# A change to a kernel

A Trainium2 kernel in Tile. Each change is traced through the code before it is run; then its result is given, and at the end why.

## The inputs

From the reference program:

~~~python
D_MODEL = 2048
BATCH = 1
SEQ = 256
DEPTH = 1
N_MIXERS = 3
PLE_DIM = 256
NORM_EPS = 1e-6
NEG_INF = -1e30
TINY = 1e-30
Q_BLOCK = 128
N_BUCKETS = 32
BUCKET_MAX_DIST = 2048
N_BIAS_HEADS = 16
LRU_WIDTH = D_MODEL
LRU_BLOCKS = 8
LRU_BLOCK_W = LRU_WIDTH // LRU_BLOCKS
CONV_W = 4
LRU_C = 8.0
DIL_PATTERNS = ((128, 1), (512, 4), (2048, 16))
N_DIL = len(DIL_PATTERNS)
DIL_HEADS = 16
DIL_HEAD_DIM = 64
DIL_WIDTH = DIL_HEADS * DIL_HEAD_DIM
DIL_IN_COLS = N_DIL * 3 * DIL_WIDTH + DIL_WIDTH
NSA_HEADS = 16
NSA_KV_GROUPS = 4
NSA_REP = NSA_HEADS // NSA_KV_GROUPS
NSA_HEAD_DIM = 128
NSA_WIDTH = NSA_HEADS * NSA_HEAD_DIM
NSA_KV_WIDTH = NSA_KV_GROUPS * NSA_HEAD_DIM
CMP_BLOCK = 32
CMP_STRIDE = 16
CMP_HIDDEN = 512
SEL_BLOCK = 64
SEL_TOPK = 16
WIN = 512
SEL_QCHUNK = 16
FORCE_BONUS = 1e4
NSA_SPLITS = (NSA_WIDTH,) + (NSA_KV_WIDTH,) * 6 + (3 * NSA_HEADS, NSA_WIDTH)
NSA_IN_COLS = sum(NSA_SPLITS)
CTX_LEN = 256
GRID_W = 64
D_CONV = D_MODEL // 2
CONV_WIDTH = 31
def setup_inputs(seed=0):
    out = dict(first_inputs(seed))
    for name, value in second_inputs(seed + 1).items():
        if name != "x":
            out[name + "_2"] = value
    return out
def setup_inputs(seed=0):
    import zlib
    import numpy as np
    out = dict(_drawn_inputs(seed))
    spreads = {}
    factors = {'a_b_r': 23.717,
     'a_b_i': 8.0,
     'ctx_2': 8.0,
     'c_ctx_2': 8.0,
     'b_mod_2': 2.765,
     'norm_pre_mix_2': 4.624,
     'norm_post_mix_2': 6.061,
     'norm_pre_mlp_2': 5.13,
     'norm_post_mlp_2': 6.042,
     'conv_dw_b_2': 42.97,
     'conv_ln_g_2': 52.377,
     'conv_ln_b_2': 200.0,
     'hgrn_lb_logits_2': 8.0,
     'hgrn_norm_g_2': 7.763}
    for name, (base, spread) in spreads.items():
        noise = np.random.default_rng([zlib.crc32(name.encode()), seed]).standard_normal(out[name].shape)
        drawn = base * np.exp(spread * noise) if base else spread * noise
        out[name] = jnp.asarray(drawn.astype(out[name].dtype))
    for name, factor in factors.items():
        out[name] = (out[name] * factor).astype(out[name].dtype)
    return out
~~~

## The kernel

This version passes the check below.

~~~python
from contextlib import ExitStack
import numpy as np
import concourse.bass as bass
import concourse.tile as tile
from concourse import mybir
from concourse._compat import with_exitstack
F32 = mybir.dt.float32
F32R = mybir.dt.float32r
BF16 = mybir.dt.bfloat16
U8 = mybir.dt.uint8
AF = mybir.ActivationFunctionType
OP = mybir.AluOpType
P = 128
T = 256
KT = 16
EPS = 1e-6
SCRATCH = {"res_d": (P, KT, T), "pp_d": (P, KT, T), "sil_d": (2, 2048)}
PRM = {}
def _prm_layout():
    off = 0
    for name, n in (
        ("norm_pre", 16), ("norm_post", 16), ("conv_w", 64), ("conv_b", 16),
        ("b_r", 16), ("b_i", 16), ("lam", 16), ("b_mod", 96),
        ("pre_mix", 16), ("post_mix", 16), ("pre_mlp", 16), ("post_mlp", 16),
        ("dw_w", 31 * 8), ("dw_b", 8), ("ln_g", 8), ("ln_b", 8),
        ("lb", 32), ("hg", 8),
    ):
        PRM[name] = (off, off + n)
        off += n
    return off
NPRM = _prm_layout()
class Bg:
    def __init__(self):
        self.q = []
    def add(self, gen):
        self.q.append(gen)
        return gen
    def run(self, budget):
        while self.q and budget > 0:
            try:
                budget -= next(self.q[0])
            except StopIteration:
                self.q.pop(0)
    def finish(self, gen):
        while gen in self.q:
            try:
                next(self.q[0])
            except StopIteration:
                self.q.pop(0)
@with_exitstack
def mixer_pair_kernel(ctx: ExitStack, tc: tile.TileContext, a):
    nc = tc.nc
    act, tt, ts, stt = nc.scalar.activation, nc.vector.tensor_tensor, nc.vector.tensor_scalar, nc.vector.scalar_tensor_tensor
    def pool(name, **kw):
        return ctx.enter_context(tc.tile_pool(name=name, **kw))
    class Scope:
        def __init__(self, name, side="left"):
            self.cm = tc.tile_pool(name=name, bufs=1, side=side)
            self.pool = self.cm.__enter__()
        def close(self):
            self.cm.__exit__(None, None, None)
    consts = pool("consts", bufs=1)
    wts = pool("wts", bufs=1)
    big = pool("big", bufs=1)
    scr = pool("scr", bufs=1)
    psum = pool("psum", bufs=1, space=bass.MemoryType.PSUM)
    def bank(tag="mm", bufs=4):
        return psum.tile([P, 512], F32, name="ps_" + tag, tag=tag, bufs=bufs)
    def s256(bufs=4):
        return scr.tile([P, T], F32, name="s256", tag="s256", bufs=bufs)
    def s512(bufs=2):
        return scr.tile([P, 512], F32, name="s512", tag="s512", bufs=bufs)
    prm = consts.tile([P, NPRM], F32, name="prm")
    ident = consts.tile([P, P], F32, name="ident")
    ones = consts.tile([P, P], F32, name="ones")
    nc.vector.memset(ones, 1.0)
    zer = consts.tile([P, T], F32, name="zer")
    nc.vector.memset(zer, 0.0)
    epsc = consts.tile([P, 1], F32, name="epsc")
    nc.vector.memset(epsc, EPS)
    def col(name, i=0, n=1):
        o = PRM[name][0] + i
        return prm[:, o:o + n]
    def derived(name, n):
        return consts.tile([P, n], F32, name=name)
    def fetch(src, halves=2):
        w = wts.tile([P, 1024 * halves], F32, name="w", tag="w", bufs=3)
        nc.sync.dma_start(w, src)
        H, L = [], []
        for i in range(halves):
            h = wts.tile([P, 1024], F32R, name="wh", tag="wh", bufs=4)
            l = wts.tile([P, 1024], F32R, name="wl", tag="wl", bufs=4)
            ws = w[:, i * 1024:(i + 1) * 1024]
            act(h, ws, AF.Copy)
            tt(l, ws, h.bitcast(F32), op=OP.subtract)
            H.append(h)
            L.append(l)
        return H, L
    def mm(out, HL, xs, ktn=KT, koff=0, woff=0):
        H, L = HL
        xh, xl = xs
        for k in range(ktn):
            b = woff + k
            hh = H[b // 8][:, (b % 8) * P:(b % 8 + 1) * P]
            ll = L[b // 8][:, (b % 8) * P:(b % 8 + 1) * P]
            nc.tensor.matmul(out, hh, xh[:, koff + k, :], start=k == 0, stop=False)
            nc.tensor.matmul(out, hh, xl[:, koff + k, :], start=False, stop=False)
            nc.tensor.matmul(out, ll, xh[:, koff + k, :], start=False, stop=k == ktn - 1)
    def mm_group(srcs, outs, xs, prepare=None):
        def part(q):
            HL = []
            for i in range(2):
                w = wts.tile([P, 1024], F32, name="w", tag="w", bufs=3)
                for j in range(2):
                    nc.sync.dma_start(w[:, j * 512:(j + 1) * 512], srcs[2 * i + j][:, q * 512:(q + 1) * 512])
                h = wts.tile([P, 1024], F32R, name="wh", tag="wh", bufs=4)
                l = wts.tile([P, 1024], F32R, name="wl", tag="wl", bufs=4)
                act(h, w, AF.Copy)
                tt(l, w, h.bitcast(F32), op=OP.subtract)
                HL.append((h, l))
            return HL
        parts = [part(0), part(1)]
        for q in range(4):
            if prepare is not None:
                prepare(q)
            for k in range(4 * q, 4 * q + 4):
                for m in range(4):
                    h, l = parts[q][m // 2]
                    c = slice((m % 2) * 512 + (k % 4) * P, (m % 2) * 512 + (k % 4 + 1) * P)
                    n = xs[0].shape[2]
                    nc.tensor.matmul(outs[m][:, :n], h[:, c], xs[0][:, k, :], start=k == 0, stop=False)
                    nc.tensor.matmul(outs[m][:, :n], h[:, c], xs[1][:, k, :], start=False, stop=False)
                    nc.tensor.matmul(outs[m][:, :n], l[:, c], xs[0][:, k, :], start=False, stop=k == KT - 1)
            if q + 2 < 4:
                parts.append(part(q + 2))
    def group_banks():
        return [bank(), bank(), bank("sc", 2), bank("sc", 2)]
    def pair(tag, n=KT, w=T):
        return (big.tile([P, n, w], F32R, name=tag + "h", tag=tag + "h"),
                big.tile([P, n, w], F32R, name=tag + "l", tag=tag + "l"))
    def split(hl, k, src):
        act(hl[0][:, k, :], src, AF.Copy)
        tt(hl[1][:, k, :], src, hl[0][:, k, :].bitcast(F32), op=OP.subtract)
    def newton(r, sq, v):
        nc.vector.reciprocal(r, sq)
        tt(sq, r, r, op=OP.mult)
        tt(sq, sq, v, op=OP.mult)
        stt(r, sq, -3.0, r, op0=OP.add, op1=OP.mult)
    def rstd(sqs, n):
        ps = bank("aux", 2)
        for h in range(2):
            for i, s in enumerate(sqs):
                nc.tensor.matmul(ps[:, h:h + 1], s[:, h * P:(h + 1) * P], ones[:, 0:1],
                                 start=i == 0, stop=i == len(sqs) - 1)
        sm = scr.tile([P, 8], F32, name="n_c", tag="n_c", bufs=2)
        sq, v, r = sm[:, 0:2], sm[:, 2:4], sm[:, 4:6]
        act(sq, ps[:, 0:2], AF.Sqrt, scale=1.0 / n, bias=epsc)
        ts(v, ps[:, 0:2], 1.0 / n, EPS, op0=OP.mult, op1=OP.add)
        newton(r, sq, v)
        out = bank("aux", 2)
        for h in range(2):
            nc.tensor.matmul(out[:, h * P:(h + 1) * P], r[:, h:h + 1].to_broadcast([P, P]), ident, start=True, stop=True)
        return out[:, :T]
    def rstd_wide(sq_, n):
        ps = bank("aux", 2)
        nc.tensor.matmul(ps, ones, sq_, start=True, stop=True)
        sq = s512()
        v = scr.tile([P, 512], F32, name="n_v", tag="n_v", bufs=1)
        r = scr.tile([P, 512], F32, name="n_r", tag="n_r", bufs=1)
        act(sq, ps, AF.Sqrt, scale=1.0 / n, bias=epsc)
        ts(v, ps, 1.0 / n, EPS, op0=OP.mult, op1=OP.add)
        newton(r, sq, v)
        return r
    class SqAcc:
        def __init__(self):
            self.acc = scr.tile([P, T], F32, name="sqacc", tag="sqacc", bufs=2)
            self.n = 0
            self.last = None
        def add(self, src):
            if self.n == 0:
                act(self.acc, src, AF.Square)
            else:
                self.flush()
                self.last = s256()
                act(self.last, src, AF.Square)
            self.n += 1
        def flush(self):
            if self.last is not None:
                tt(self.acc, self.acc, self.last, op=OP.add)
                self.last = None
        def parts(self):
            self.flush()
            return [self.acc]
    bg = Bg()
    rsc = Scope("res")
    res = rsc.pool.tile([P, KT, T], F32, name="res")
    plp = Scope("ple0")
    pt = s512().rearrange("p (k t) -> p k t", k=2)
    nc.sync.dma_start(pt, a["p"])
    pth = plp.pool.tile([P, 2, T], F32R, name="pth")
    ptl = plp.pool.tile([P, 2, T], F32R, name="ptl")
    act(pth, pt, AF.Copy)
    tt(ptl, pt, pth.bitcast(F32), op=OP.subtract)
    pp = plp.pool.tile([P, KT, T], F32, name="pp")
    for u in range(2):
        HL = fetch(a["ple_w_proj"][u])
        if u == 0:
            for i in range(4):
                nc.sync.dma_start(res[:, 4 * i:4 * i + 4, :], a["x"][:, 4 * i:4 * i + 4, :])
            nc.sync.dma_start(prm, a["prm"])
            nc.sync.dma_start(ident, a["ident"])
        for m in range(8):
            ps = bank()
            mm(ps[:, :T], HL, (pth, ptl), ktn=2, woff=2 * m)
            act(pp[:, 8 * u + m, :], ps[:, :T], AF.Copy, scale=0.5)
    nc.sync.dma_start(a["pp_d"], pp)
    plp.close()
    gpre = derived("gpre", 16)
    ts(gpre, col("norm_pre", 0, 16), -0.5, None, op0=OP.mult)
    gpost = derived("gpost", 16)
    ts(gpost, col("norm_post", 0, 16), -0.5, None, op0=OP.mult)
    sq = SqAcc()
    for k in range(KT):
        sq.add(res[:, k, :])
    r2 = rstd(sq.parts(), 2048)
    U = pair("A")
    def u_tiles(q):
        for k in range(4 * q, 4 * q + 4):
            t = s256()
            stt(t, res[:, k, :], gpre[:, k:k + 1], r2, op0=OP.mult, op1=OP.mult)
            split(U, k, t)
    sp4 = derived("sp4", 16)
    sn4 = derived("sn4", 16)
    hbr = derived("hbr", 16)
    hbi = derived("hbi", 16)
    def lru_params():
        e = derived("sp_e", 16)
        s = derived("sp_s", 16)
        s2 = derived("sp_s2", 16)
        lam = col("lam", 0, 16)
        ts(s, lam, -1.0, None, op0=OP.mult)
        tt(e, s, lam, op=OP.min)
        act(e, e, AF.Exp)
        ts(sp4, s, 0.0, None, op0=OP.max)
        ts(s, e, 2.0, None, op0=OP.add)
        nc.vector.reciprocal(s2, s)
        tt(s, e, s2, op=OP.mult)
        tt(s2, s, s, op=OP.mult)
        ts(e, s2, 1.0 / 17, 1.0 / 15, op0=OP.mult, op1=OP.add)
        for d in (13, 11, 9, 7, 5, 3, 1):
            tt(e, e, s2, op=OP.mult)
            ts(e, e, 1.0 / d, None, op0=OP.add)
        tt(e, e, s, op=OP.mult)
        stt(sp4, e, 2.0, sp4, op0=OP.mult, op1=OP.add)
        ts(sp4, sp4, 4.0, None, op0=OP.mult)
        ts(sn4, sp4, -1.0, None, op0=OP.mult)
        ts(hbr, col("b_r", 0, 16), 0.5, None, op0=OP.mult)
        ts(hbi, col("b_i", 0, 16), 0.5, None, op0=OP.mult)
    lru_params()
    mod = derived("mod", 96)
    modc = derived("modc", 32)
    parts = derived("parts", 2 * 128)
    def silu_rows():
        t = scr.tile([16, 2, P], F32, name="sil", tag="sil")
        for i, n in enumerate(("c", "c_ctx")):
            nc.sync.dma_start(t[:, i, :], a[n].rearrange("(k p) -> k p", p=P))
        th = scr.tile([16, 2, P], F32, name="silt", tag="silt")
        act(th, t, AF.Tanh, scale=0.5)
        ts(th, th, 0.5, 0.5, op0=OP.mult, op1=OP.add)
        tt(t, t, th, op=OP.mult)
        for i in range(2):
            nc.sync.dma_start(a["sil_d"][i].rearrange("(k p) -> k p", p=P), t[:, i, :])
    def dots(js, jx, pl, bufs=2):
        for i in range(2):
            rows = {}
            for s_, jj in ((0, js), (1, jx)):
                if jj:
                    rows[s_] = pl.tile([P, 1024], F32, name="row", tag=f"row{s_}", bufs=1)
                    src = a["sil_d"][s_, i * 1024:(i + 1) * 1024]
                    nc.sync.dma_start(rows[s_], bass.AP(tensor=src.tensor, offset=src.offset, ap=[[0, P], [1, 1024]]))
            for j in sorted(set(js) | set(jx)):
                w = pl.tile([P, 1024], F32, name="wm", tag="wm", bufs=bufs)
                nc.sync.dma_start(w, a["w_mod"][j][:, i * 1024:(i + 1) * 1024])
                for s_, jj in ((0, js), (1, jx)):
                    if j in jj:
                        junk = pl.tile([P, 1024], BF16, name="junk", tag="junk", bufs=1)
                        o = i * 128 + s_ * 96 + j
                        stt(junk, w, 1.0, rows[s_], op0=OP.mult, op1=OP.mult, accum_out=parts[:, o:o + 1])
                        yield 1150
        for s_, jj, dst in ((0, js, mod), (1, jx, modc)):
            if jj:
                lo, n = jj[0], len(jj)
                o = s_ * 96 + lo
                tt(dst[:, lo:lo + n], parts[:, o:o + n], parts[:, 128 + o:128 + o + n], op=OP.add)
                tt(dst[:, lo:lo + n], dst[:, lo:lo + n], col("b_mod", lo, n), op=OP.add)
    silu_rows()
    ph = Scope("mod1", "right")
    mod_gen = bg.add(dots(range(32), range(16), ph.pool))
    lru = Scope("lru")
    Y = pair("B")
    XB, XC, AA, BT, HH = {}, {}, {}, {}, {}
    def xb_units(j, pss=None):
        xbp = lru.pool.tile([P, 2, T + 4], F32, name="xbp", tag="xbp", bufs=1)
        nc.vector.memset(xbp[:, :, 0:3], 0.0)
        for i in range(2):
            m = 2 * j + i
            if pss is None:
                HL = fetch(a["a_w_in"][m])
                ps = bank()
                mm(ps[:, :T], HL, U)
            else:
                ps = pss[i]
            act(xbp[:, i, 3:T + 3], ps[:, :T], AF.Copy)
            if pss is None:
                bg.run(2200)
        xc = lru.pool.tile([P, 2, T], F32, name="xc", tag="xc", bufs=2)
        xch = lru.pool.tile([P, 2, T], F32R, name="xch", tag="xch", bufs=2)
        xcl = lru.pool.tile([P, 2, T], F32R, name="xcl", tag="xcl", bufs=2)
        for i in range(2):
            m = 2 * j + i
            act(xc[:, i, :], xbp[:, i, 0:T], AF.Identity, scale=col("conv_w", m), bias=col("conv_b", m))
            for q in range(1, 4):
                stt(xc[:, i, :], xbp[:, i, q:q + T], col("conv_w", 16 * q + m), xc[:, i, :], op0=OP.mult, op1=OP.add)
        act(xch, xc, AF.Copy)
        tt(xcl, xc, xch.bitcast(F32), op=OP.subtract)
        XC[j] = (xc, xch, xcl)
    def ri_unit(j):
        xc, xch, xcl = XC.pop(j)
        HL = fetch(a["a_w_ri"][j], 1)
        th = lru.pool.tile([P, 2, 2, T], F32, name="th", tag="th", bufs=1)
        for g in range(2):
            for i in range(2):
                ps = bank()
                mm(ps[:, :T], HL, (xch, xcl), ktn=2, woff=g * 4 + i * 2)
                act(th[:, g, i, :], ps[:, :T], AF.Tanh, scale=0.5,
                    bias=(hbr if g == 0 else hbi)[:, 2 * j + i:2 * j + i + 1])
        aa = lru.pool.tile([P, 2, T], F32, name="aa", tag="aa", bufs=1)
        pw = lru.pool.tile([P, 2, T], F32, name="pw", tag="pw", bufs=2)
        for i in range(2):
            m = 2 * j + i
            act(aa[:, i, :], th[:, 0, i, :], AF.Exp, scale=sn4[:, m:m + 1], bias=sn4[:, m:m + 1])
            act(pw[:, i, :], th[:, 0, i, :], AF.Tanh, scale=sp4[:, m:m + 1], bias=sp4[:, m:m + 1])
        sqa = th[:, 0]
        act(sqa, aa, AF.Square)
        stt(pw, sqa, 1.0, pw, op0=OP.add, op1=OP.mult)
        act(pw, pw, AF.Sqrt, scale=0.25)
        bt = th[:, 1]
        stt(bt, bt, 1.0, xc, op0=OP.add, op1=OP.mult)
        tt(bt, bt, pw, op=OP.mult)
        hh = pw
        for i in range(2):
            nc.vector.tensor_tensor_scan(hh[:, i, :], aa[:, i, :], bt[:, i, :], 0.0, op0=OP.mult, op1=OP.add)
        HH[j] = hh
    def gate_units(j):
        hh = HH.pop(j)
        for i in range(2):
            m = 2 * j + i
            HL = fetch(a["a_w_in"][16 + m])
            ps = bank()
            mm(ps[:, :T], HL, U)
            th = s256()
            act(th, ps[:, :T], AF.Tanh, scale=0.5)
            stt(th, th, 1.0, ps[:, :T], op0=OP.add, op1=OP.mult)
            stt(th, th, 0.5, hh[:, i, :], op0=OP.mult, op1=OP.mult)
            split(Y, m, th)
            bg.run(2200)
    pss = group_banks()
    mm_group([a["a_w_in"][m] for m in range(4)], pss, U, u_tiles)
    xb_units(0, pss[0:2])
    xb_units(1, pss[2:4])
    for j in range(8):
        ri_unit(j)
        if j + 2 < 8:
            xb_units(j + 2)
        gate_units(j)
    lru.close()
    yph = Scope("y1")
    y = yph.pool.tile([P, KT, T], F32, name="y1")
    sq = SqAcc()
    for m in range(16):
        HL = fetch(a["a_w_out"][m])
        ps = bank()
        mm(ps[:, :T], HL, Y)
        act(y[:, m, :], ps[:, :T], AF.Copy, scale=gpost[:, m:m + 1])
        sq.add(ps[:, :T])
        bg.run(2600)
    r2 = rstd(sq.parts(), 2048)
    h1 = pair("A")
    def h1_tiles(q):
        for k in range(4 * q, 4 * q + 4, 2):
            yk, xk = y[:, k:k + 2, :], res[:, k:k + 2, :]
            tt(yk, yk, r2[:, None, :].to_broadcast([P, 2, T]), op=OP.mult)
            tt(xk, xk, yk, op=OP.add)
            act(h1[0][:, k:k + 2, :], xk, AF.Copy)
            tt(h1[1][:, k:k + 2, :], xk, h1[0][:, k:k + 2, :].bitcast(F32), op=OP.subtract)
    pss = group_banks()
    mm_group([a["ple_w_gate"][m] for m in range(4)], pss, h1, h1_tiles)
    yph.close()
    plp = Scope("ple")
    pp = plp.pool.tile([P, KT, T], F32, name="pp")
    nc.sync.dma_start(pp, a["pp_d"])
    sq = SqAcc()
    for m in range(16):
        if m < 4:
            ps = pss[m]
        else:
            HL = fetch(a["ple_w_gate"][m])
            ps = bank()
            mm(ps[:, :T], HL, h1)
        th = s256()
        act(th, ps[:, :T], AF.Tanh, scale=0.5)
        stt(th, th, 1.0, pp[:, m, :], op0=OP.add, op1=OP.mult)
        tt(res[:, m, :], res[:, m, :], th, op=OP.add)
        sq.add(res[:, m, :])
        if m >= 4:
            bg.run(2800)
    plp.close()
    bg.finish(mod_gen)
    hpre = derived("hpre", 16)
    ts(hpre, col("pre_mix", 0, 16), -0.5, None, op0=OP.mult)
    gm = derived("gm", 16)
    stt(gm, mod[:, 16:32], 1.0, hpre, op0=OP.add, op1=OP.mult)
    gc_ = derived("gc_", 16)
    ph.close()
    def modulated(dst, src, r, g, sh, ks):
        for k in ks:
            t = s256()
            stt(t, src[:, k, :], g[:, k:k + 1], r, op0=OP.mult, op1=OP.mult)
            act(dst[0][:, k, :], t, AF.Identity, bias=sh[:, k:k + 1])
            stt(dst[1][:, k, :], t, sh[:, k:k + 1], dst[0][:, k, :].bitcast(F32), op0=OP.add, op1=OP.subtract)
    r2 = rstd(sq.parts(), 2048)
    X = pair("A")
    pss = group_banks()
    mm_group([a["w_cvg"][m] for m in range(4)], pss, X,
             lambda q: modulated(X, res, r2, gm, mod[:, 0:16], range(4 * q, 4 * q + 4)))
    nc.sync.dma_start(a["res_d"], res)
    rsc.close()
    cx = Scope("ctx", "right")
    xc_t = cx.pool.tile([P, KT, T], F32, name="ctx")
    for i in range(2):
        nc.sync.dma_start(xc_t[:, 8 * i:8 * i + 8, :], a["ctx"][:, 8 * i:8 * i + 8, :])
    C = pair("B")
    def ctx_prep():
        yield from dots([], range(16, 32), cx.pool)
        stt(gc_, modc[:, 16:32], 1.0, hpre, op0=OP.add, op1=OP.mult)
        sq = SqAcc()
        for k in range(KT):
            sq.add(xc_t[:, k, :])
            yield 350
        r = rstd(sq.parts(), 2048)
        rc = cx.pool.tile([P, T], F32, name="rc")
        nc.vector.tensor_copy(rc, r)
        yield 3500
        for k in range(KT):
            modulated(C, xc_t, rc, gc_, modc[:, 0:16], [k])
            yield 700
    ctx_gen = bg.add(ctx_prep())
    hq = Scope("hq")
    CV = hq.pool.tile([P, 8, T], F32, name="CV")
    Q = hq.pool.tile([P, 8, T], F32, name="Q")
    def conv_task(t, src):
        o = CV[:, t, :]
        if t < 4:
            o4 = o.rearrange("p (r w) -> p r w", r=4)
            for j in range(31):
                if j == 0:
                    ts(o4, src[:, :, 0:64], col("dw_w", t), col("dw_b", t), op0=OP.mult, op1=OP.add)
                else:
                    stt(o4, src[:, :, j:j + 64], col("dw_w", 8 * j + t), o4, op0=OP.mult, op1=OP.add)
                yield 350
        else:
            ts(o, src, col("dw_w", 8 * 15 + t), col("dw_b", t), op0=OP.mult, op1=OP.add)
            yield 220
            for d in (1, 2, 3):
                n = T - 64 * d
                stt(o[:, 0:n], src[:, 64 * d:T], col("dw_w", 8 * (15 + d) + t), o[:, 0:n], op0=OP.mult, op1=OP.add)
                stt(o[:, 64 * d:T], src[:, 0:n], col("dw_w", 8 * (15 - d) + t), o[:, 64 * d:T], op0=OP.mult, op1=OP.add)
                yield 2 * n + 130
    def cv_units(t, pss=None):
        for i in range(2):
            if pss is None:
                HL = fetch(a["w_cvg"][2 * t + i])
                ps = bank()
                mm(ps[:, :T], HL, X)
            else:
                ps = pss[i]
            if i == 0:
                cv = s256()
                act(cv, ps[:, :T], AF.Copy, scale=0.5)
            else:
                th = s256()
                act(th, ps[:, :T], AF.Tanh, scale=0.5)
            if pss is None:
                bg.run(2600)
        if t < 4:
            u = hq.pool.tile([P, 4, 94], F32, name="up", tag="up", bufs=4)
            nc.vector.memset(u, 0.0)
            stt(u[:, :, 15:79], th.rearrange("p (r w) -> p r w", r=4), 1.0,
                cv.rearrange("p (r w) -> p r w", r=4), op0=OP.add, op1=OP.mult)
        else:
            u = hq.pool.tile([P, T], F32, name="uv", tag="uv", bufs=2)
            stt(u, th, 1.0, cv, op0=OP.add, op1=OP.mult)
        if t < 4:
            bg.add(conv_task(t, u))
        else:
            for _ in conv_task(t, u):
                pass
    lbt = derived("lbt", 16)
    lbe = derived("lbe", 16)
    c1 = derived("c1", 16)
    c2 = derived("c2", 16)
    c2n = derived("c2n", 16)
    l0, l1 = col("lb", 0, 16), col("lb", 16, 16)
    tt(lbt, l0, l1, op=OP.max)
    tt(c1, l0, lbt, op=OP.subtract)
    tt(c2, l1, lbt, op=OP.subtract)
    act(c1, c1, AF.Exp)
    act(c2, c2, AF.Exp)
    tt(c2, c1, c2, op=OP.add)
    nc.vector.reciprocal(lbe, c2)
    tt(lbt, c1, lbe, op=OP.mult)
    ts(c1, lbt, 0.5, 0.5, op0=OP.mult, op1=OP.add)
    ts(c2, lbt, -0.5, 0.5, op0=OP.mult, op1=OP.add)
    ts(c2n, c2, -1.0, None, op0=OP.mult)
    hng = derived("hng", 8)
    ts(hng, col("hg", 0, 8), -0.25, None, op0=OP.mult)
    masks = consts.tile([P, 7, P], U8, name="masks")
    for o, n in ((0, 4), (4, 3)):
        mk = s512()[:, :n * P].rearrange("p (l t) -> p l t", l=n)
        nc.sync.dma_start(mk, a["masks"][:, o:o + n, :])
        nc.vector.tensor_copy(masks[:, o:o + n, :], mk)
    def q_unit(h):
        HL = fetch(a["w_q"][h])
        ps = bank()
        mm(ps[:, :T], HL, X)
        th = s256()
        act(th, ps[:, :T], AF.Tanh, scale=0.5)
        q_ = s256()
        act(q_, ps[:, :T], AF.Copy, scale=0.5 * P ** -0.5)
        stt(Q[:, h, :], th, 1.0, q_, op0=OP.add, op1=OP.mult)
        bg.run(2600)
    def i_units(g):
        V = hpl.tile([P, 2, 512], F32, name="V", tag="V", bufs=1)
        VC = hpl.tile([P, 2, 512], F32, name="VC", tag="VC", bufs=1)
        acc = {}
        for u in range(4):
            H, L = fetch(a["w_i"][4 * g + u])
            for s, xs in ((0, X), (1, C)):
                for b in range(2):
                    if u == 0:
                        acc[s, b] = bank()
                    for k in range(4):
                        kk = 4 * u + k
                        hh = H[k // 2][:, (k % 2) * 512:(k % 2 + 1) * 512]
                        ll = L[k // 2][:, (k % 2) * 512:(k % 2 + 1) * 512]
                        xh = xs[0][:, kk, b * P:(b + 1) * P]
                        xl = xs[1][:, kk, b * P:(b + 1) * P]
                        nc.tensor.matmul(acc[s, b], xh, hh, start=kk == 0, stop=False)
                        nc.tensor.matmul(acc[s, b], xh, ll, start=False, stop=False)
                        nc.tensor.matmul(acc[s, b], xl, hh, start=False, stop=kk == 15)
            bg.run(7000)
        for s, dst in ((0, V), (1, VC)):
            for b in range(2):
                act(dst[:, b, :], acc[s, b], AF.Copy)
        return V, VC
    def half(x, arr, b, side):
        return x[:, arr].rearrange("p h t -> p (h t)").rearrange("p (n s b) -> p n s b", s=2, b=b)[:, :, side, :]
    def hgrn_task(hp, V, VC, ZY, FT, FC):
        q2 = Q[:, 2 * hp:2 * hp + 2, :]
        def vcol(v, b, h):
            o = ((2 * hp + h) % 4) * P
            return v[:, b, o:o + P]
        S0p = bank("aux", 2)
        for h in range(2):
            for d in range(2):
                pr = hpl.tile([P, T + 1], F32, name="pr", tag="pr", bufs=1)
                ks = hpl.tile([P, T], F32, name="ks", tag="ks", bufs=1)
                if d == 0:
                    nc.vector.memset(pr[:, T:T + 1], 1.0)
                    nc.vector.tensor_tensor_scan(pr[:, T - 1::-1], FC[:, 0, h, ::-1], zer, 1.0, op0=OP.mult, op1=OP.add)
                    stt(ks, FC[:, 0, h, :], 1.0, pr[:, 1:T + 1], op0=OP.subtract, op1=OP.mult)
                else:
                    nc.vector.memset(pr[:, 0:1], 1.0)
                    nc.vector.tensor_tensor_scan(pr[:, 1:T + 1], FC[:, 1, h, :], zer, 1.0, op0=OP.mult, op1=OP.add)
                    stt(ks, FC[:, 1, h, :], 1.0, pr[:, 0:T], op0=OP.subtract, op1=OP.mult)
                pt_ = bank("sc", 2)
                for b in range(2):
                    nc.tensor.transpose(pt_[:, b * P:(b + 1) * P], ks[:, b * P:(b + 1) * P], ident)
                kst = hpl.tile([P, T], F32, name="kst", tag="kst", bufs=1)
                act(kst, pt_[:, :T], AF.Copy)
                o_ = S0p[:, (2 * h + d) * P:(2 * h + d + 1) * P]
                for b in range(2):
                    nc.tensor.matmul(o_, kst[:, b * P:(b + 1) * P], vcol(VC, b, h), start=b == 0, stop=b == 1)
                yield 900
        S0 = hpl.tile([P, 512], F32, name="S0", tag="S0", bufs=1)
        act(S0, S0p, AF.Copy, scale=-1.0)
        tt(ZY[:, 0], q2, FT[:, 1], op=OP.mult)
        tt(ZY[:, 2], q2, FT[:, 0], op=OP.mult)
        yield 1200
        Kt = hpl.tile([P, 512], F32, name="Kt", tag="Kt", bufs=1)
        tt(Kt.rearrange("p (h t) -> p h t", h=2), ZY[:, 1], ZY[:, 3], op=OP.add)
        SC = hpl.tile([P, 2, 4, P], F32, name="SC", tag="SC", bufs=1)
        def scores(Kt, rhs):
            sp = bank("sc", 2)
            for h in range(2):
                for k in range(2):
                    o = h * T + k * P
                    nc.tensor.matmul(sp[:, o:o + P], Kt[:, o:o + P], rhs(h, k), start=True, stop=True)
            return sp
        sp = scores(Kt, lambda h, k: q2[:, h, k * P:(k + 1) * P])
        act(SC[:, :, 0:4:3, :], sp.rearrange("p (h k t) -> p h k t", h=2, k=2), AF.Copy)
        yield 700
        TT = FT
        z0 = ZY[:, 0, 0, 0:P]
        pd = list(list(z0.ap)[0])
        arr = 2 * T
        for lv in range(7):
            b = 1 << lv
            def diag(a0, off, n):
                return bass.AP(tensor=z0.tensor, offset=z0.offset + a0 * arr + off,
                               ap=[pd, [2 * b, n // (2 * b)], [2 * arr + b, 2], [1, b]])
            Kt = hpl.tile([P, 512], F32, name="Kt", tag="Kt", bufs=1)
            act(Kt.rearrange("p (n s j) -> p n s j", s=2, j=b), diag(1, 0, 512), AF.Copy)
            sp = scores(Kt, lambda h, k: diag(0, h * T + k * P, P))
            for h in range(2):
                nc.vector.copy_predicated(SC[:, h, 0:4:3, :], masks[:, lv, None, :].to_broadcast([P, 2, P]),
                                          sp[:, h * T:(h + 1) * T].rearrange("p (k t) -> p k t", k=2))
            yield 700
            n = 512 // (2 * b)
            def tot(d, side):
                v = TT[:, d].rearrange("p h n -> p (h n)").rearrange("p (n s) -> p n s", s=2)
                return v[:, :, side, None].to_broadcast([P, n, b])
            for arr_, side, d in ((2, 1, 0), (0, 0, 1), (1, 0, 0), (3, 1, 1)):
                z = half(ZY, arr_, b, side)
                tt(z, z, tot(d, 1 - side), op=OP.mult)
            T2 = hpl.tile([P, 2, 2, T // (2 * b)], F32, name=f"T{2 * b}", tag=f"T{2 * b}", bufs=1)
            v = TT.rearrange("p d h n -> p (d h n)").rearrange("p (n s) -> p n s", s=2)
            tt(T2.rearrange("p d h n -> p (d h n)"), v[:, :, 0], v[:, :, 1], op=OP.mult)
            TT = T2
            yield 1600
        sp = bank("sc", 2)
        for h in range(2):
            nc.tensor.matmul(sp[:, h * T:h * T + P], ZY[:, 1, h, 0:P], ZY[:, 2, h, P:T], start=True, stop=True)
            nc.tensor.matmul(sp[:, h * T + P:(h + 1) * T], ZY[:, 3, h, P:T], ZY[:, 0, h, 0:P], start=True, stop=True)
        act(SC[:, :, 1:3, :], sp.rearrange("p (h k t) -> p h k t", h=2, k=2), AF.Copy)
        for h in range(2):
            ts(ZY[:, 2, h, P:T], ZY[:, 2, h, P:T], TT[:, 0, h, 0:1], None, op0=OP.mult)
            ts(ZY[:, 0, h, 0:P], ZY[:, 0, h, 0:P], TT[:, 1, h, 1:2], None, op0=OP.mult)
        yield 700
        op_ = bank("aux", 2)
        for h in range(2):
            o = op_[:, h * T:(h + 1) * T]
            for b in range(2):
                nc.tensor.matmul(o, vcol(V, b, h), SC[:, h, 2 * b:2 * b + 2, :], start=b == 0, stop=False)
            nc.tensor.matmul(o, S0[:, 2 * h * P:(2 * h + 1) * P], ZY[:, 2, h, :], start=False, stop=False)
            nc.tensor.matmul(o, S0[:, (2 * h + 1) * P:(2 * h + 2) * P], ZY[:, 0, h, :], start=False, stop=True)
        sqo = s512()
        act(q2, op_.rearrange("p (h t) -> p h t", h=2), AF.Copy)
        act(sqo, op_, AF.Square)
        yield 300
        r = rstd_wide(sqo, P)
        yield 6000
        for h in range(2):
            hd = 2 * hp + h
            stt(Q[:, hd, :], Q[:, hd, :], hng[:, hd:hd + 1], r[:, h * T:(h + 1) * T], op0=OP.mult, op1=OP.mult)
        yield 1500
    def head_units(hp, V, VC):
        ZY = hpl.tile([P, 4, 2, T], F32, name="ZY", tag="ZY", bufs=1)
        FT = hpl.tile([P, 2, 2, T], F32, name="FT", tag="FT", bufs=1)
        FC = hpl.tile([P, 2, 2, T], F32, name="FC", tag="FC", bufs=1)
        for d in range(2):
            for h in range(2):
                hd = 2 * hp + h
                HL = fetch(a["w_ff" if d == 0 else "w_fb"][hd])
                ps = bank()
                mm(ps[:, :T], HL, X)
                mm(ps[:, T:], HL, C)
                th = s512()
                act(th, ps, AF.Tanh, scale=0.5)
                ci = 8 * d + hd
                a1, a2, a2n = c1[:, ci:ci + 1], c2[:, ci:ci + 1], c2n[:, ci:ci + 1]
                ts(FT[:, d, h, :], th[:, :T], a2, a1, op0=OP.mult, op1=OP.add)
                ts(ZY[:, 1 + 2 * d, h, :], th[:, :T], a2n, a2, op0=OP.mult, op1=OP.add)
                ts(FC[:, d, h, :], th[:, T:], a2, a1, op0=OP.mult, op1=OP.add)
                bg.run(7000)
        return bg.add(hgrn_task(hp, V, VC, ZY, FT, FC))
    cv_units(0, pss[0:2])
    cv_units(1, pss[2:4])
    for t in range(2, 8):
        cv_units(t)
    for h in range(8):
        q_unit(h)
    bg.finish(ctx_gen)
    cx.close()
    hgs = Scope("hg", "right")
    hpl = hgs.pool
    vv = i_units(0)
    g0 = head_units(0, *vv)
    g1 = head_units(1, *vv)
    bg.finish(g1)
    vv = i_units(1)
    g2 = head_units(2, *vv)
    g3 = head_units(3, *vv)
    lg = derived("lg", 8)
    lbh = derived("lbh", 8)
    ts(lg, col("ln_g", 0, 8), -0.25, None, op0=OP.mult)
    ts(lbh, col("ln_b", 0, 8), 0.5, None, op0=OP.mult)
    def ln_task():
        sm = s256()
        tt(sm, CV[:, 0, :], CV[:, 1, :], op=OP.add)
        for t in range(2, 8):
            tt(sm, sm, CV[:, t, :], op=OP.add)
        ps = bank("aux", 2)
        nc.tensor.matmul(ps[:, :T], ones, sm, start=True, stop=True)
        mu = s256()
        act(mu, ps[:, :T], AF.Copy, scale=1.0 / 1024)
        yield 2600
        sq = SqAcc()
        for t in range(8):
            tt(CV[:, t, :], CV[:, t, :], mu, op=OP.subtract)
            sq.add(CV[:, t, :])
        r2 = rstd(sq.parts(), 1024)
        yield 5000
        for t in range(8):
            z = s256()
            stt(z, CV[:, t, :], lg[:, t:t + 1], r2, op0=OP.mult, op1=OP.mult)
            th = s256()
            act(th, z, AF.Tanh, bias=lbh[:, t:t + 1])
            act(z, z, AF.Identity, bias=lbh[:, t:t + 1])
            stt(CV[:, t, :], th, 1.0, z, op0=OP.add, op1=OP.mult)
            yield 700
    def g_unit(h):
        HL = fetch(a["w_g"][h])
        ps = bank()
        mm(ps[:, :T], HL, X)
        th = s256()
        act(th, ps[:, :T], AF.Tanh, scale=0.5)
        stt(th, th, 1.0, ps[:, :T], op0=OP.add, op1=OP.mult)
        tt(Q[:, h, :], Q[:, h, :], th, op=OP.mult)
    ln_gen = bg.add(ln_task())
    for h in range(6):
        g_unit(h)
        bg.run(3500)
    bg.finish(ln_gen)
    g_unit(6)
    g_unit(7)
    hgs.close()
    mg = Scope("mg", "right")
    CS = (mg.pool.tile([P, 8, T], F32R, name="csh"), mg.pool.tile([P, 8, T], F32R, name="csl"))
    OH = (mg.pool.tile([P, 8, T], F32R, name="ozh"), mg.pool.tile([P, 8, T], F32R, name="ozl"))
    M = pair("B")
    TG = {}
    def gate_unit(m, w):
        HL = fetch(a[w][m])
        ps = bank()
        mm(ps[:, :T], HL, X)
        TG[w, m] = mg.pool.tile([P, T], F32, name="tg", tag="tg", bufs=6)
        act(TG[w, m], ps[:, :T], AF.Tanh, scale=0.5)
        bg.run(2600)
    def po_unit(m):
        HL = fetch(a["w_po"][m])
        yc = bank()
        mm(yc[:, :T], HL, CS, ktn=8)
        yh = bank()
        mm(yh[:, :T], HL, OH, ktn=8, woff=8)
        tg, th = TG.pop(("w_gc", m)), TG.pop(("w_gh", m))
        stt(tg, tg, 1.0, yc[:, :T], op0=OP.add, op1=OP.mult)
        stt(th, th, 1.0, yh[:, :T], op0=OP.add, op1=OP.mult)
        tt(tg, tg, th, op=OP.add)
        act(M[0][:, m, :], tg, AF.Copy, scale=0.5)
        stt(M[1][:, m, :], tg, 0.5, M[0][:, m, :].bitcast(F32), op0=OP.mult, op1=OP.subtract)
        bg.run(1300)
    gate_unit(0, "w_gc")
    gate_unit(0, "w_gh")
    for t in range(8):
        split(CS, t, CV[:, t, :])
    for t in range(8):
        split(OH, t, Q[:, t, :])
    hq.close()
    ph = Scope("mod2")
    mod_a = bg.add(dots(range(32, 48), [], ph.pool, 3))
    mod_b = bg.add(dots(range(48, 80), [], ph.pool, 3))
    for m in range(16):
        if m < 15:
            gate_unit(m + 1, "w_gc")
            gate_unit(m + 1, "w_gh")
        po_unit(m)
    mg.close()
    bg.finish(mod_a)
    gam = derived("gam", 16)
    stt(gam, col("post_mix", 0, 16), -0.5, mod[:, 32:48], op0=OP.mult, op1=OP.mult)
    yph = Scope("y2")
    y = yph.pool.tile([P, KT, T], F32, name="y2")
    rsc = Scope("res2", "right")
    res = rsc.pool.tile([P, KT, T], F32, name="res2")
    nc.sync.dma_start(res, a["res_d"])
    sq = SqAcc()
    for m in range(16):
        HL = fetch(a["w_out"][m])
        ps = bank()
        mm(ps[:, :T], HL, M)
        act(y[:, m, :], ps[:, :T], AF.Copy, scale=gam[:, m:m + 1])
        sq.add(ps[:, :T])
        bg.run(2600)
    bg.finish(mod_b)
    hml = derived("hml", 16)
    ts(hml, col("pre_mlp", 0, 16), -0.5, None, op0=OP.mult)
    gml = derived("gml", 16)
    stt(gml, mod[:, 64:80], 1.0, hml, op0=OP.add, op1=OP.mult)
    shf = mod[:, 48:64]
    H2 = pair("A", KT, T + 2)
    shb = shf[:, :, None].to_broadcast([P, KT, 2])
    act(H2[0][:, :, T:], shb, AF.Copy)
    tt(H2[1][:, :, T:], shb, H2[0][:, :, T:].bitcast(F32), op=OP.subtract)
    r2 = rstd(sq.parts(), 2048)
    sq = SqAcc()
    def h2_tiles(q):
        for k in range(4 * q, 4 * q + 4, 2):
            yk, xk = y[:, k:k + 2, :], res[:, k:k + 2, :]
            tt(yk, yk, r2[:, None, :].to_broadcast([P, 2, T]), op=OP.mult)
            tt(xk, xk, yk, op=OP.add)
            for j in (k, k + 1):
                act(H2[0][:, j, :T], res[:, j, :], AF.Copy, scale=gml[:, j:j + 1])
                stt(H2[1][:, j, :T], res[:, j, :], gml[:, j:j + 1], H2[0][:, j, :T].bitcast(F32),
                    op0=OP.mult, op1=OP.subtract)
                sq.add(res[:, j, :])
    pss = group_banks()
    mm_group([a["mlp_w1"][m] for m in range(4)], pss, H2, h2_tiles)
    r2p = rstd(sq.parts(), 2048)
    yph.close()
    ph.close()
    acp = Scope("acc")
    rr = acp.pool.tile([P, T], F32, name="rr")
    nc.vector.tensor_copy(rr, r2p)
    acc = acp.pool.tile([P, KT, T], F32, name="acc")
    mod_c = bg.add(dots(range(80, 96), [], acp.pool))
    sq = SqAcc()
    gaf = derived("gaf", 16)
    for c in range(4):
        Hd = pair("B")
        for m in range(16):
            if c == 0 and m < 4:
                ps = pss[m]
            else:
                HL = fetch(a["mlp_w1"][16 * c + m])
                ps = bank()
                mm(ps[:, :T + 2], HL, H2)
            sc1 = acp.pool.tile([P, 1], F32, name="sc1", tag="sc1", bufs=4)
            nc.vector.tensor_copy(sc1, ps[:, T:T + 1])
            t = s256()
            tt(t, ps[:, :T], rr, op=OP.mult)
            act(t, t, AF.Relu, bias=sc1)
            act(t, t, AF.Square)
            split(Hd, m, t)
            if not (c == 0 and m < 4):
                bg.run(1500)
        for m in range(16):
            HL = fetch(a["mlp_w2"][16 * c + m])
            ps = bank()
            mm(ps[:, :T], HL, Hd)
            if c == 0:
                act(acc[:, m, :], ps[:, :T], AF.Copy)
            else:
                tt(acc[:, m, :], acc[:, m, :], ps[:, :T], op=OP.add)
            if c == 3:
                sq.add(acc[:, m, :])
                act(acc[:, m, :], acc[:, m, :], AF.Copy, scale=gaf[:, m:m + 1])
            bg.run(1500)
        if c == 2:
            bg.finish(mod_c)
            stt(gaf, col("post_mlp", 0, 16), -0.5, mod[:, 80:96], op0=OP.mult, op1=OP.mult)
    r2 = rstd(sq.parts(), 2048)
    for k in range(0, KT, 4):
        yk, xk = acc[:, k:k + 4, :], res[:, k:k + 4, :]
        tt(yk, yk, r2[:, None, :].to_broadcast([P, 4, T]), op=OP.mult)
        tt(xk, xk, yk, op=OP.add)
        nc.sync.dma_start(a["out"][:, k:k + 4, :], xk)
    acp.close()
    rsc.close()
def _cols(v):
    return np.ascontiguousarray(np.asarray(v).reshape(-1, P).T)
def _act(x):
    x = np.asarray(x)
    n = x.shape[1] // P
    return np.ascontiguousarray(x.reshape(x.shape[0], n, P).transpose(2, 1, 0))
def _wt(w):
    k, m = w.shape
    return np.ascontiguousarray(w.reshape(k // P, P, m // P, P).transpose(2, 1, 0, 3)).reshape(m // P, P, k)
def _layout(i):
    g = {k: np.asarray(v) for k, v in i.items()}
    d = {}
    lb = g["hgrn_lb_logits_2"]
    prm = {
        "norm_pre": g["norm_pre"][0], "norm_post": g["norm_post"][0], "conv_w": g["a_conv_w"][0].reshape(-1),
        "conv_b": g["a_conv_b"][0], "b_r": g["a_b_r"][0].reshape(-1), "b_i": g["a_b_i"][0].reshape(-1),
        "lam": g["a_lam"][0], "b_mod": g["b_mod_2"][0], "pre_mix": g["norm_pre_mix_2"][0],
        "post_mix": g["norm_post_mix_2"][0], "pre_mlp": g["norm_pre_mlp_2"][0], "post_mlp": g["norm_post_mlp_2"][0],
        "dw_w": g["conv_dw_w_2"][0].reshape(-1), "dw_b": g["conv_dw_b_2"][0], "ln_g": g["conv_ln_g_2"][0],
        "ln_b": g["conv_ln_b_2"][0], "lb": lb.transpose(1, 0, 2).reshape(-1), "hg": g["hgrn_norm_g_2"][0],
    }
    d["prm"] = np.concatenate([_cols(prm[n]) for n in PRM], axis=1)
    d["x"] = _act(g["x"][0])
    d["ctx"] = _act(g["ctx_2"][0])
    d["p"] = _act(g["p"][0, 0])
    d["c"] = np.ascontiguousarray(g["c_2"][0])
    d["c_ctx"] = np.ascontiguousarray(g["c_ctx_2"])
    d["w_mod"] = np.ascontiguousarray(g["w_mod_2"][0].T).reshape(96, P, 2048)
    d["a_w_in"] = _wt(g["a_w_in"][0])
    ri = np.stack([g["a_w_r"][0], g["a_w_i"][0]], axis=1)
    d["a_w_ri"] = np.ascontiguousarray(ri.reshape(8, 2, 2, P, 2, P).transpose(0, 3, 1, 4, 2, 5)).reshape(8, P, 1024)
    d["a_w_out"] = _wt(g["a_w_out"][0])
    d["ple_w_proj"] = np.ascontiguousarray(
        _wt(g["ple_w_proj"][0]).reshape(2, 8, P, T).transpose(0, 2, 1, 3)).reshape(2, P, 2048)
    d["ple_w_gate"] = _wt(g["ple_w_gate"][0])
    w = g["w_in_2"][0]
    d["w_i"] = np.ascontiguousarray(
        w[:, :1024].reshape(4, 4, P, 2, 512).transpose(3, 0, 2, 1, 4)).reshape(8, P, 2048)
    for n, o, m in (("w_ff", 1024, 1024), ("w_fb", 2048, 1024), ("w_q", 3072, 1024), ("w_g", 4096, 1024),
                    ("w_gc", 7168, 2048), ("w_gh", 9216, 2048)):
        d[n] = _wt(w[:, o:o + m])
    d["w_cvg"] = np.stack([_wt(w[:, 5120:6144]), _wt(w[:, 6144:7168])], axis=1).reshape(16, P, 2048)
    d["w_po"] = np.concatenate([_wt(g["conv_pw_w_2"][0]), _wt(g["hgrn_out_w_2"][0])], axis=2)
    d["w_out"] = _wt(g["w_out_2"][0])
    d["mlp_w1"] = _wt(g["mlp_w1_2"][0])
    d["mlp_w2"] = np.concatenate([_wt(g["mlp_w2_2"][0][c * 2048:(c + 1) * 2048]) for c in range(4)], axis=0)
    d["ident"] = np.eye(P, dtype=np.float32)
    s = np.arange(P)
    xor = s[:, None] ^ s[None, :]
    d["masks"] = np.stack([((xor >> l) == 1) for l in range(7)], axis=1).astype(np.float32)
    return {k: np.ascontiguousarray(v) for k, v in d.items()}
def kernel(**inputs):
    import concourse.bacc as _bacc
    from concourse.bass_utils import run_bass_kernel_spmd as _run
    arrays = _layout(inputs)
    nc = _bacc.Bacc("TRN2", target_bir_lowering=False, num_devices=1)
    aps = {n: nc.dram_tensor("in_" + n, v.shape, mybir.dt.from_np(v.dtype), kind="ExternalInput").ap()
           for n, v in arrays.items()}
    aps["out"] = nc.dram_tensor("out", (P, KT, T), F32, kind="ExternalOutput").ap()
    for n, shape in SCRATCH.items():
        aps[n] = nc.dram_tensor(n, shape, F32, kind="Internal").ap()
    with tile.TileContext(nc) as tc:
        mixer_pair_kernel(tc, aps)
    r = _run(nc, [{"in_" + n: v for n, v in arrays.items()}], core_ids=[0])
    out = np.asarray(r.results[0]["out"])
    return np.ascontiguousarray(out.transpose(2, 1, 0)).reshape(1, T, 2048)
~~~

## The check

Each version is built for the chip and then run in the instruction-level simulator with its race detector on. The run must end, and the outputs must be finite and agree with the reference within bounds. A version can fail by a data race, a semaphore race, a deadlock, NaN or inf, wrong values, a read of memory that it has not written, or a refusal by the build. The simulator fills memory that was never written with NaN and refuses most reads of bytes that still belong to an earlier tile. Tile gives a tile its slot at its first write; tiles of one tag take their slots in the order in which the code first writes them, while other ready work may be reordered; a deadlock over slots is found when the kernel is built.

## Change 1, to the kernel above

~~~diff
--- before.py
+++ after.py
@@ -83,19 +83,21 @@
         return prm[:, o:o + n]
     def derived(name, n):
         return consts.tile([P, n], F32, name=name)
+    def fetch_half(src):
+        w = wts.tile([P, 1024], F32, name="w", tag="w", bufs=4)
+        if isinstance(src, list):
+            n = 1024 // len(src)
+            for j, s_ in enumerate(src):
+                nc.sync.dma_start(w[:, j * n:(j + 1) * n], s_)
+        else:
+            nc.sync.dma_start(w, src)
+        h = wts.tile([P, 1024], F32R, name="wh", tag="wh", bufs=4)
+        l = wts.tile([P, 1024], F32R, name="wl", tag="wl", bufs=4)
+        act(h, w, AF.Copy)
+        tt(l, w, h.bitcast(F32), op=OP.subtract)
+        return h, l
     def fetch(src, halves=2):
-        w = wts.tile([P, 1024 * halves], F32, name="w", tag="w", bufs=3)
-        nc.sync.dma_start(w, src)
-        H, L = [], []
-        for i in range(halves):
-            h = wts.tile([P, 1024], F32R, name="wh", tag="wh", bufs=4)
-            l = wts.tile([P, 1024], F32R, name="wl", tag="wl", bufs=4)
-            ws = w[:, i * 1024:(i + 1) * 1024]
-            act(h, ws, AF.Copy)
-            tt(l, ws, h.bitcast(F32), op=OP.subtract)
-            H.append(h)
-            L.append(l)
-        return H, L
+        return tuple(zip(*[fetch_half(src[:, i * 1024:(i + 1) * 1024]) for i in range(halves)]))
     def mm(out, HL, xs, ktn=KT, koff=0, woff=0):
         H, L = HL
         xh, xl = xs
@@ -108,17 +110,7 @@
             nc.tensor.matmul(out, ll, xh[:, koff + k, :], start=False, stop=k == ktn - 1)
     def mm_group(srcs, outs, xs, prepare=None):
         def part(q):
-            HL = []
-            for i in range(2):
-                w = wts.tile([P, 1024], F32, name="w", tag="w", bufs=3)
-                for j in range(2):
-                    nc.sync.dma_start(w[:, j * 512:(j + 1) * 512], srcs[2 * i + j][:, q * 512:(q + 1) * 512])
-                h = wts.tile([P, 1024], F32R, name="wh", tag="wh", bufs=4)
-                l = wts.tile([P, 1024], F32R, name="wl", tag="wl", bufs=4)
-                act(h, w, AF.Copy)
-                tt(l, w, h.bitcast(F32), op=OP.subtract)
-                HL.append((h, l))
-            return HL
+            return [fetch_half([srcs[2 * i + j][:, q * 512:(q + 1) * 512] for j in range(2)]) for i in range(2)]
         parts = [part(0), part(1)]
         for q in range(4):
             if prepare is not None:
@@ -192,6 +184,7 @@
             self.flush()
             return [self.acc]
     bg = Bg()
+    bgm = Bg()
     rsc = Scope("res")
     res = rsc.pool.tile([P, KT, T], F32, name="res")
     plp = Scope("ple0")
@@ -261,10 +254,10 @@
     modc = derived("modc", 32)
     parts = derived("parts", 2 * 128)
     def silu_rows():
-        t = scr.tile([16, 2, P], F32, name="sil", tag="sil")
+        t = s256()[0:16].rearrange("k (s p) -> k s p", s=2)
         for i, n in enumerate(("c", "c_ctx")):
             nc.sync.dma_start(t[:, i, :], a[n].rearrange("(k p) -> k p", p=P))
-        th = scr.tile([16, 2, P], F32, name="silt", tag="silt")
+        th = s256()[0:16].rearrange("k (s p) -> k s p", s=2)
         act(th, t, AF.Tanh, scale=0.5)
         ts(th, th, 0.5, 0.5, op0=OP.mult, op1=OP.add)
         tt(t, t, th, op=OP.mult)
@@ -559,13 +552,14 @@
                         nc.tensor.matmul(acc[s, b], xh, ll, start=False, stop=False)
                         nc.tensor.matmul(acc[s, b], xl, hh, start=False, stop=kk == 15)
             bg.run(7000)
+            bgm.run(2300)
         for s, dst in ((0, V), (1, VC)):
             for b in range(2):
                 act(dst[:, b, :], acc[s, b], AF.Copy)
         return V, VC
     def half(x, arr, b, side):
         return x[:, arr].rearrange("p h t -> p (h t)").rearrange("p (n s b) -> p n s b", s=2, b=b)[:, :, side, :]
-    def hgrn_task(hp, V, VC, ZY, FT, FC):
+    def hgrn_task(hp, V, VC, ZY, FT, FC, TL):
         q2 = Q[:, 2 * hp:2 * hp + 2, :]
         def vcol(v, b, h):
             o = ((2 * hp + h) % 4) * P
@@ -633,7 +627,8 @@
             for arr_, side, d in ((2, 1, 0), (0, 0, 1), (1, 0, 0), (3, 1, 1)):
                 z = half(ZY, arr_, b, side)
                 tt(z, z, tot(d, 1 - side), op=OP.mult)
-            T2 = hpl.tile([P, 2, 2, T // (2 * b)], F32, name=f"T{2 * b}", tag=f"T{2 * b}", bufs=1)
+            o = 4 * (T - T // b)
+            T2 = TL[:, o:o + 4 * T // (2 * b)].rearrange("p (d h n) -> p d h n", d=2, h=2)
             v = TT.rearrange("p d h n -> p (d h n)").rearrange("p (n s) -> p n s", s=2)
             tt(T2.rearrange("p d h n -> p (d h n)"), v[:, :, 0], v[:, :, 1], op=OP.mult)
             TT = T2
@@ -668,6 +663,7 @@
         ZY = hpl.tile([P, 4, 2, T], F32, name="ZY", tag="ZY", bufs=1)
         FT = hpl.tile([P, 2, 2, T], F32, name="FT", tag="FT", bufs=1)
         FC = hpl.tile([P, 2, 2, T], F32, name="FC", tag="FC", bufs=1)
+        TL = hpl.tile([P, 4 * T], F32, name="TL", tag="FC", bufs=1)
         for d in range(2):
             for h in range(2):
                 hd = 2 * hp + h
@@ -683,7 +679,8 @@
                 ts(ZY[:, 1 + 2 * d, h, :], th[:, :T], a2n, a2, op0=OP.mult, op1=OP.add)
                 ts(FC[:, d, h, :], th[:, T:], a2, a1, op0=OP.mult, op1=OP.add)
                 bg.run(7000)
-        return bg.add(hgrn_task(hp, V, VC, ZY, FT, FC))
+                bgm.run(2300)
+        return bg.add(hgrn_task(hp, V, VC, ZY, FT, FC, TL))
     cv_units(0, pss[0:2])
     cv_units(1, pss[2:4])
     for t in range(2, 8):
@@ -694,6 +691,8 @@
     cx.close()
     hgs = Scope("hg", "right")
     hpl = hgs.pool
+    mod_a = bgm.add(dots(range(32, 48), [], hpl))
+    mod_b = bgm.add(dots(range(48, 64), [], hpl))
     vv = i_units(0)
     g0 = head_units(0, *vv)
     g1 = head_units(1, *vv)
@@ -744,6 +743,7 @@
     bg.finish(ln_gen)
     g_unit(6)
     g_unit(7)
+    bgm.finish(mod_b)
     hgs.close()
     mg = Scope("mg", "right")
     CS = (mg.pool.tile([P, 8, T], F32R, name="csh"), mg.pool.tile([P, 8, T], F32R, name="csl"))
@@ -778,15 +778,13 @@
         split(OH, t, Q[:, t, :])
     hq.close()
     ph = Scope("mod2")
-    mod_a = bg.add(dots(range(32, 48), [], ph.pool, 3))
-    mod_b = bg.add(dots(range(48, 80), [], ph.pool, 3))
+    mod_c = bg.add(dots(range(64, 80), [], ph.pool, 3))
     for m in range(16):
         if m < 15:
             gate_unit(m + 1, "w_gc")
             gate_unit(m + 1, "w_gh")
         po_unit(m)
     mg.close()
-    bg.finish(mod_a)
     gam = derived("gam", 16)
     stt(gam, col("post_mix", 0, 16), -0.5, mod[:, 32:48], op0=OP.mult, op1=OP.mult)
     yph = Scope("y2")
@@ -802,7 +800,7 @@
         act(y[:, m, :], ps[:, :T], AF.Copy, scale=gam[:, m:m + 1])
         sq.add(ps[:, :T])
         bg.run(2600)
-    bg.finish(mod_b)
+    bg.finish(mod_c)
     hml = derived("hml", 16)
     ts(hml, col("pre_mlp", 0, 16), -0.5, None, op0=OP.mult)
     gml = derived("gml", 16)
~~~

### Trace

**Step 1. Hunks in order.**
- `fetch_half`: tag `w` becomes [P,1024] with 4 slots instead of [P,2048] with 3; `wh`, `wl` keep 4 slots each. `fetch` and `mm_group.part` are built on it.
- `bgm = Bg()`: a second generator queue.
- `silu_rows`: tiles `sil` and `silt` become views of `s256`.
- `i_units` and `head_units`: an extra `bgm.run(2300)`.
- `hgrn_task`: new argument `TL`; tiles T2 to T128 become slices of `TL`.
- `head_units`: `TL = hpl.tile([P, 4 * T], F32, name="TL", tag="FC", bufs=1)`.
- `mod_a`, `mod_b` (rows 32..63) move to `bgm` in `hpl`; `mod_c` takes rows 64..79; the finishes move.

**Step 2. Does the new `fetch` return what its callers index?** `zip(*[(h0,l0),(h1,l1)])` gives `((h0,h1),(l0,l1))`, unpacked as `H, L` in `mm` and in `i_units`. With `halves=1` (`a_w_ri`, 1024 columns) the result is `((h0,),(l0,))` and `b // 8` is 0 for b up to 7. In `part`, `n = 512` and two DMAs fill columns 0..1023 before `act(h, w, ...)` reads them. Every byte is written under the same names; the formats agree.

**Step 3. `silu_rows`.** `s256()[0:16]` is [16,256], viewed as [16,2,128]. Both `i` DMAs fill all of `t`; `th` is written by the Tanh over its full view. Two of the four slots are used, and the last reads are the DMAs to `sil_d`. No gap.

**Step 4. Slices of `TL`.** `o = 4 * (T - T // b)`, length `4 * T // (2 * b)`. b=1: o=0, length 512. b=2: o=512, length 256. b=8: o=4·(256−32)=896, length 64. b=64: o=4·252=1008, length 8, ending at 1016 of 1024. The slices are disjoint, and each level reads the slice written just before it. The final `TT[:, 1, h, 1:2]` lies in a [2,2,2] view. The indices hold.

**Step 5. The `mod` moves.** `gam` reads `mod[:, 32:48]`; `shf` reads 48:64. `bgm.finish(mod_b)` runs the queue from its head, so `mod_a` and then `mod_b` finish before `hgs.close()`. Rows 64..79 are read by `gml` after `bg.finish(mod_c)`. The later `mod_c` is a new binding for 80..95. All columns have a writer before their first read.

**Step 6. Space.** The `hg` pool gains row0 4096 + `wm` 2·4096 + `junk` 2048 = 14336 bytes per partition. Gone are 8192 in `wts` (24576 to 16384), 2048 in `scr`, and the seven T tiles of 16·254 = 4064 bytes before padding. The net is about level; the whole total is not formed.

**Step 7. Tag `FC`, one slot, now holds two kinds of tile. In which order are they first written?**
`FC(0)` is first written in `head_units(0)` by `ts(FC[:, d, h, :], th[:, T:], a2, a1, ...)`. The generator `hgrn_task(0)` is queued only at `return bg.add(...)`, so nothing of it is emitted inside `head_units(0)`.
Then `head_units(1)`, trip d=0, h=0: it emits the writes of `FT(1)`, `ZY(1)` and `FC(1)`, and only after them `bg.run(7000)`. The first instruction of `hgrn_task(0)` can come no earlier than that run, whether or not conv tasks are still ahead of it in the queue. `TL(0)` is first written inside that task by `tt(T2..., v[:, :, 0], v[:, :, 1], op=OP.mult)` at lv=0.
The order of first writes for tag `FC` is therefore FC(0), FC(1), TL(0). With one slot, TL(0) must wait for the release of FC(1), which depends on every accessor of FC(1), including the scans and `stt(ks, FC[...])` in `hgrn_task(1)`.

**Step 8. Was the old order legal, with FC(1) written in the code before `hgrn_task(0)` reads FC(0)?** Yes: the write of FC(1) waits, while the task's own instructions are ready and may be moved ahead; the T tiles had their own tags, so FT(0) and ZY(0) could come free. The `s512` ring also allowed it: with no conv task ahead, the runs of 7000 give lv0 in run 1 (5500+2300=7800), lv1 to lv3 plus 700 in run 2, and the rest through `sqo` in run 3, and ZY(0) is last read by the matmuls into `op_` before `sqo`. Early work thus needed nothing from head 1.

**Step 9. Can FC(1) be released before TL(0) is written?**
At lv=0, `TT = FT`, so the `tt` that writes TL(0) is also a reader of FT(0). FT(0) has one slot, so `ts(FT[:, 0, 0, :], ...)` of head 1 waits for that `tt`.
That `ts` reads th(1,0,0), a tile of `s512` with two slots. th(1,0,0) and th(1,0,1) fill both, and neither is released until its `ts` into FT(1) has run. th(1,1,0) therefore cannot be written, so `FC(1)[:, 1, 0, :]` is never written, so the `hgrn_task(1)` scan over it cannot run, and FC(1) is not released.
The ring: TL(0) write waits for FC(1) release; FC(1) release waits for the d=1 writes; these wait for th(1,1,0); that waits for th(1,0,0) release; that waits for the FT(1) write; that waits for FT(0) release; that waits for the TL(0) write.

**Step 10. Could reordering break the ring?** Other ready work may move, but the first writes within tag `FC` keep their order, and TL(0) stands behind FC(1). Each edge is a data read or a one-tag slot. A second path also closes: the reads of FC(1) need `ks` (one slot), freed only by the transposes into `bank("sc", 2)` tiles, whose order puts the banks of task 0's lv1 to lv6 ahead of them, and those scores need ZY(0) values scaled by `tot` of TL(0). Neither path depends on durations.

**Step 11. Remaining places.** `bgm` interleaves with `bg`, but its tags `row0`, `wm` and `junk` are its own within `hpl`. `parts` columns differ per j and per half. Nothing else fails there.

**Step 12. Weighing.** The space sum of step 6 is a small risk and level by the bytes counted. The slot ring of steps 7 to 10 is certain on every schedule. The forecast is that scheduling at build finds a deadlock over tag `FC`.

Verdict before the run: it deadlocks (chance of passing: 4 in 100).

### Result

The version deadlocked.

~~~text
DeadlockException: Deadlock detected!
Tile FT_8454 (needed by I-8568, InstTensorScalarPtr from kernel.py::678) is waiting for a slot of tag 'FT' (without tag= or offset=, a tile's tag is its name) of pool 'hg' (bufs=1); all of that tag's slots are held by FT_7942.
Tile ZY_8453 (needed by I-8569, InstTensorScalarPtr from kernel.py::679) is waiting for a slot of tag 'ZY' (without tag= or offset=, a tile's tag is its name) of pool 'hg' (bufs=1); all of that tag's slots are held by ZY_7941.
Tile TL_7944 (needed by I-8646, InstTensorTensor from kernel.py::633) is waiting for a slot of tag 'FC' of pool 'hg' (bufs=1); all of that tag's slots are held by FC_8455.
Tile pr_9167 (needed by I-9169, InstMemset from kernel.py::573) is waiting for a slot of tag 'pr' (without tag= or offset=, a tile's tag is its name) of pool 'hg' (bufs=1); all of that tag's slots are held by pr_9155.
Tile s512_8939 (needed by I-8940, InstActivation from kernel.py::675) is waiting for a slot of tag 's512' (without tag= or offset=, a tile's tag is its name) of pool 'scr' (bufs=2); all of that tag's slots are held by s512_8566, s512_8766.
Tile wh_9481 (needed by I-9483, InstActivation from kernel.py::96) is waiting for a slot of tag 'wh' (without tag= or offset=, a tile's tag is its name) of pool 'wts' (bufs=4); all of that tag's slots are held by wh_9341, wh_9347, wh_9413, wh_9419.
Tile w_9623 (needed by I-9624, InstDMACopy from kernel.py::93) is waiting for a slot of tag 'w' (without tag= or offset=, a tile's tag is its name) of pool 'wts' (bufs=4); all of that tag's slots are held by w_9479, w_9485, w_9547, w_9553.
Tile ps_mm_9377 (needed by I-9378, InstMatmult from kernel.py::551) is waiting for a slot of tag 'mm' of pool 'psum' (bufs=4); all of that tag's slots are held by ps_mm_8842, ps_mm_9019, ps_mm_9351, ps_mm_9364.
[cut]
~~~

## Trying a fix

Step 7 found it: `TL_7944`, wanted by line 633, waits for tag 'FC' held by `FC_8455`, while `FT_8454` waits for `FT_7942` and `s512_8939` for two held slots. A repair can give the levels storage already held by their own task; a separate `TL` tag would cost another 4096 bytes.

~~~diff
--- before.py
+++ after.py
@@ -664,5 +664,5 @@
         FT = hpl.tile([P, 2, 2, T], F32, name="FT", tag="FT", bufs=1)
         FC = hpl.tile([P, 2, 2, T], F32, name="FC", tag="FC", bufs=1)
-        TL = hpl.tile([P, 4 * T], F32, name="TL", tag="FC", bufs=1)
+        TL = FC.rearrange("p d h n -> p (d h n)")
         for d in range(2):
             for h in range(2):
~~~

The levels now reuse the dead elements of their own FC tile, after its scans and `stt` reads, so no second tile is requested. FC(0) stays held longer, but its last use is the `ts` on `TT`, ahead of the `op_` matmuls that release ZY(0) and ahead of `sqo`, so head 1 waits no later than it already did for ZY. Space does not grow; the `hg` phase counts to roughly 212480 of about 212800 bytes, which leaves padding as the main risk. Chance of passing: 88 in 100.

The patched version passed the check.

The patched version passed in the simulator and was not run on a chip. The pass confirms that keeping the levels in each head pair's own FC tile cures the fault, and that the space fits. It does not confirm the byte total of the forecast. The patch gives up an overlap: the next FC must now wait until the last `ts` on `TT` has read the levels. No other printed tag shows the same slip.

## Why change 1 failed

A one-slot tag serves its tiles in the order of their first writes, so no earlier tile may need, before its release, anything that the later tile's write produces. The order comes from the check's text, the wait from the message. Before the change each T tile had its own tag, so no level's first write stood behind the next head pair's `FC`.

On a chip. The build stops while the instructions are being ordered, so no program exists and nothing reaches a chip.

The trace in hindsight. Steps 7 and 9 decided it. False in step 10: that the lv1 scores need ZY(0) values scaled by `tot` of TL(0). At lv=0 `TT` is `FT`, so the lv1 scores read ZY scaled from FT(0), and only the scores of lv2 to lv6 wait for TL(0); the second path still closes through those. The message bears on the unwritten d=1 part: it lists `pr_9167` waiting for `pr_9155`, likely the `pr` of the first d=1 trip of `hgrn_task(1)`. The printed part names no 'sc' tile, so it neither shows nor refutes the second path. The first run shows that Tile's reordering did not break the ring. The pass of the patched version, which requests no added tile, settles the space doubt of step 6 for the patched version.

To carry over. When a tile is moved onto another tile's one-slot tag, list the first writes of that tag in emission order across the generators, and check that each earlier tile can be released without anything the later tile's write must first produce.
